# A change to a kernel

A Trainium2 kernel in Tile. Each change is traced through the code before it is run; then its result is given, and at the end why.

## The inputs

From the reference program:

~~~python
D_MODEL = 1024
BATCH = 1
SEQ = 128
DEPTH = 1
DEC_BATCH = 1
DEC_SEQ = 1024
PAST_LEN = 128
GRID_W = 64
N_HEADS_A = 8
DK_A = 64
DV_A = 2 * DK_A
E_A = N_HEADS_A * DV_A
N_HEADS_R = 8
DK_R = 64
DV_R = 2 * DK_R
E_R = N_HEADS_R * DV_R
CHUNK = 128
Q_BLOCK = 128
ROPE_BASE = 10000.0
QA_W = N_HEADS_A * 2 * DK_A
KA_W = N_HEADS_A * 2 * DK_A
VA_W = E_A
ZA_W = E_A
QR_W = N_HEADS_R * DK_R
KR_W = N_HEADS_R * DK_R
VR_W = E_R
ZR_W = E_R
IN_W = QA_W + KA_W + VA_W + ZA_W + QR_W + KR_W + VR_W + ZR_W
IN_SPLITS = (QA_W, QA_W + KA_W, QA_W + KA_W + VA_W, QA_W + KA_W + VA_W + ZA_W,
             QA_W + KA_W + VA_W + ZA_W + QR_W, QA_W + KA_W + VA_W + ZA_W + QR_W + KR_W,
             QA_W + KA_W + VA_W + ZA_W + QR_W + KR_W + VR_W)
DEEPNORM_ALPHA = (2.0 * DEPTH) ** 0.25
DEEPNORM_BETA = (8.0 * DEPTH) ** -0.25
MOD_EPS = 1e-6
LN_EPS = 1e-5
kernel_name = "diff_retention_adaln_prefix_step"
F32 = jnp.float32
_first_inputs = setup_inputs
~~~

The reference program's inputs, by name, type and shape:

~~~text
x_prompt: float32 [1, 128, 1024]
x_sample: float32 [1, 1024, 1024]
cache_attn_k: float32 [1, 1, 128, 8, 128]
cache_attn_v: float32 [1, 1, 128, 8, 128]
state_ret_fwd: float32 [1, 1, 8, 64, 128]
state_ret_bwd: float32 [1, 1, 8, 64, 128]
c: float32 [1, 1024]
c_ctx: float32 [1024]
w_mod: float32 [1, 1024, 3072]
b_mod: float32 [1, 3072]
w_in: float32 [1, 1024, 7168]
lam_params: float32 [1, 4, 64]
subln_g: float32 [1, 128]
ret_decay: float32 [1, 2, 8]
ret_gn_g: float32 [1, 1024]
w_pa: float32 [1, 1024, 1024]
w_pr: float32 [1, 1024, 1024]
w_gate: float32 [1, 1024, 2048]
b_gate: float32 [1, 2048]
w_out: float32 [1, 1024, 1024]
ln_g: float32 [1, 1024]
ln_b: float32 [1, 1024]
~~~

## The kernel

This version passes the check below. Parts that the changes do not touch are left out, as marked.

~~~python
import heapq
import math
from contextlib import ExitStack
import numpy as np
import concourse.bass as bass
import concourse.tile as tile
from concourse import mybir
from concourse._compat import with_exitstack
F32 = mybir.dt.float32
F32R = mybir.dt.float32r
AF = mybir.ActivationFunctionType
ALU = mybir.AluOpType
AX = mybir.AxisListType
PSUM = bass.MemoryType.PSUM
P = 128
D = 1024
KT = D // P
NL = 1024
NT = NL + P
NTILE = NT // P
NH = 8
CW = 384
# ... lines 23 to 32 left out
    def __init__(self):
        self.t = 0.0
        self.e = {"act": 0.0, "dve": 0.0, "pool": 0.0}
        self.q = []
        self.n = 0
        self.banks = {}
        self.pend = {}
        self.ready = {}
    def op(self, eng, cost, after=None):
# ... lines 42 to 100 left out
def hybrid_step(ctx: ExitStack, tc: tile.TileContext, I: dict, O: dict):
    nc = tc.nc
    sch = Sched()
    done = {}
    def mm(out, lhsT, rhs, start, stop):
        n = rhs.free_size()
        sch.t += max(n / 2400, 0.107) if lhsT.dtype == F32R else max(n / 600, 0.214)
        nc.tensor.matmul(out, lhsT=lhsT, rhs=rhs, start=start, stop=stop)
# ... lines 109 to 111 left out
    def act(out, in_, func=AF.Copy, after=None, **kw):
        nc.scalar.activation(out, in_, func, **kw)
        extra = sum(not isinstance(v, (int, float)) for v in kw.values())
        return sch.op("act", 0.06 + out.free_size() / 1200 + 0.09 * extra, after)
    def v_tt(out, a, b, op, after=None):
# ... lines 117 to 122 left out
    def v_stt(out, a, s, b, op0, op1, after=None, **kw):
        nc.vector.scalar_tensor_tensor(out, a, s, b, op0=op0, op1=op1, **kw)
        return sch.op("dve", 0.12 + a.free_size() / 960, after)
    def v_recip(out, a, after=None):
        nc.vector.reciprocal(out, a)
        return sch.op("dve", 0.07 + out.free_size() * 0.00625, after)
    def v_bn(out, a, after=None):
        nc.vector.bn_stats(out, a)
        return sch.op("dve", 0.07 + a.free_size() / 960, after)
    def p_tt(out, a, b, op, after=None):
        nc.gpsimd.tensor_tensor(out, a, b, op=op)
        return sch.op("pool", 0.2 + out.free_size() * (0.17 if op == ALU.pow else 0.00205), after)
    def p_ts(out, a, s1, op0, after=None):
        nc.gpsimd.tensor_scalar(out, a, s1, None, op0=op0)
        return sch.op("pool", 0.2 + out.free_size() * 0.0013, after)
    def hi_of(out, src, after=None):
        return act(out, src, after=after)
    def lo_of(eng, out, src, hi, after=None):
        return (v_tt if eng == "v" else p_tt)(out, src, hi.bitcast(F32), ALU.subtract, after)
    def rstd_of(out, var, eps, after=None):
        f = p_ts(out, var, eps, ALU.add, after)
        return p_tt(out, out, mhalf[:, 0:out.free_size()], ALU.pow, f)
    def dma(out, in_):
        nc.sync.dma_start(out=out, in_=in_)
    Kd = tc.dram_tile((NH, P, 2, 1280), F32, name="Kd")
    Qh = tc.dram_tile((NH, P, NT), F32, name="Qh")
    Ql = tc.dram_tile((NH, P, NT), F32, name="Ql")
    Vd = tc.dram_tile((NH, P, 2, 10, P), F32, name="Vd")
    OAd = tc.dram_tile((2, NH, P, NT), F32, name="OAd")
    ORd = tc.dram_tile((2, NH, P, NT), F32, name="ORd")
# ... lines 153 to 158 left out
    big = ctx.enter_context(tc.tile_pool(name="big", bufs=1))
    wp = ctx.enter_context(tc.tile_pool(name="wp", bufs=2))
    pz = ctx.enter_context(tc.tile_pool(name="pz", bufs=1))
    PS = {}
    def psum_pool(es, tag, bufs):
        pool = es.enter_context(tc.tile_pool(name="ps_" + tag, bufs=bufs, space=PSUM, reuse_waits="tile"))
        PS[tag] = (pool, bufs)
        sch.banks.pop(tag, None)
# ... lines 167 to 175 left out
    Y = big.tile([P, 2, KT, NT], F32R, name="Y")
    ident = const.tile([P, P], F32, name="ident")
    ones = const.tile([P, 2], F32, name="ones")
    mhalf = const.tile([P, 16], F32, name="mhalf")
    bg = const.tile([P, 16], F32, name="bg")
    bm = const.tile([P, 24], F32, name="bm")
    subg = const.tile([P, 1], F32, name="subg")
# ... lines 183 to 200 stand in the diff
                f = hi_of(h, r)
# ... lines 202 to 214 stand in the diff
            if self.kind == "W":
                for c in range(NC):
                    cs = slice(c * CW, (c + 1) * CW)
                    yield room("dn")
                    if self.pre is not None:
# ... lines 220 to 225 stand in the diff
                    tok[0] = self.evac(c, ps[:, :CW])
                    yield 0
            else:
                for i in range(NTILE):
                    ts = slice(i * P, (i + 1) * P)
                    yield room("dn")
# ... lines 232 to 241 stand in the diff
                    yield 0
    def dense(nxt, mark):
        cur = nxt()
        cur.load()
        yield 0
        cur.split("v")
        ahead = nxt()
# ... lines 249 to 268 stand in the diff
        with es:
            xnT = p0.tile([P, KT, NT], F32, name="xnT")
            cond = p0.tile([P, KT, 2], F32, name="cond")
            sc = p0.tile([P, KT, 2], F32, name="sc")
            sh = p0.tile([P, KT, 2], F32, name="sh")
            m1 = p0.tile([P, KT, 2], F32, name="m1")
            def p0x(name):
                return p0.tile([P, D], F32, tag="xt", name=name, bufs=6)
            xt, wm = [], {}
            def load_x(i):
                if i in (6, 7):
                    t = pz.tile([P, NT], F32, tag="o_sb", name="xt", bufs=2)[:, :D]
                elif i == 8:
                    t = wp.tile([P, 1024], F32, tag="raw", name="raw", bufs=3)
                else:
                    t = p0x("xt")
                dma(t, I["x"][i])
                xt.append(t)
            def load_wm(kind, j):
                t = wm[kind, j] = p0x("wm")
# ... lines 289 to 304 left out
            junk = p0.tile([P, D], mybir.dt.bfloat16, name="junk")
# ... lines 306 to 311 left out
            def stats(i):
                st = p0.tile([P, 2, 6], F32, tag="st", name="st", bufs=2)
                for g in range(2):
                    v_bn(st[:, g, :], xt[i][:, g * 512:(g + 1) * 512])
                mv = p0.tile([P, 2], F32, tag="mv", name="mv", bufs=4)
                nc.vector.bn_aggr(mv, st)
                rs = p0.tile([P, 2], F32, tag="rs", name="rs", bufs=4)
                rstd_of(rs[:, 0:1], mv[:, 1:2], MOD_EPS)
                nrm[i] = (mv, rs)
            scb = []
            def cond_rows(r):
                scb.append(p0.tile([P, D], F32, name=f"scb{r}"))
# ... lines 324 to 413 left out
            def k_part(n, k, part):
                hi, lo = vw[n]
                for c in range(NC):
                    ps, cs = acc[n][c][:, :CW], slice(c * CW, (c + 1) * CW)
                    if part == 0:
                        mm(ps, hi[0][:, k, :], Y[:, 0, k, cs], k == 0, False)
                        mm(ps, lo[0][:, k, :], Y[:, 0, k, cs], False, False)
                    else:
                        mm(ps, hi[0][:, k, :], Y[:, 1, k, cs], False, k == KT - 1)
            for k in range(KT - 2):
# ... lines 424 to 427 left out
                if k < 3:
                    for q in range(3 * k, min(3 * k + 3, KT)):
# ... lines 430 to 434 left out
            mod(KT - 1)
        def last_parts(n):
            for k in (KT - 2, KT - 1):
                for part in range(2):
                    k_part(n, k, part)
# ... lines 440 to 445 stand in the diff
        psum_pool(es_ps, "tp", 2)
        R = {}
        P_A = {}
        def r_job(nm, p):
            def evac(c, ps):
                if c == 0:
                    R[nm, p] = P_A["pa"].tile([P, NT], F32, tag=nm, name=nm)
                f = act(R[nm, p][:, c * CW:(c + 1) * CW], ps)
                if c == NC - 1:
                    done[nm, p] = f
                return f
            return Job("W", [I["w_" + nm][p]], y_of, evac,
                       gate=lambda: 0.0 if p == 0 or ("core", 2 * p - 1) in done else None)
# ... lines 459 to 463 left out
        def qk_job(kind, h):
            k = kind == "k"
            st = {}
            def evac(c, ps):
                n = min(CW, NL - c * CW)
                cs = slice(c * CW, c * CW + n)
                sch.guard("rt", 1 if c == 0 else 2)
                if c == 0:
                    st["h"] = P_A["pa"].tile([P, NT], F32R, tag="qkh", name="qkh")
                    st["l"] = P_A["pa"].tile([P, NT], F32R, tag="qkl", name="qkl")
                hh, ll = st["h"], st["l"]
                sw = pz.tile([P, CW], F32, tag="tz", name="sw", bufs=2)
                rt = P_A["pa"].tile([P, CW], F32, tag="rt", name="rt", bufs=2)
                nc.vector.stream_shuffle(sw[:, :n], ps[:, :n], SWAP)
                f1 = sch.op("dve", 0.07 + n / 960)
                f2 = v_tt(rt[:, :n], ps[:, :n], P_A["rc"][:, cs], ALU.mult)
                if n < CW:
                    f2 = max(f2, act(rt[:, n:], ps[:, n:]))
                    if k:
                        dma(O["nk"][h], rt[:, n:])
                f3 = p_tt(sw[:, :n], sw[:, :n], P_A["rsn"][:, cs], ALU.mult, f1)
                f3 = p_tt(rt[:, :n], rt[:, :n], sw[:, :n], ALU.add, max(f2, f3))
                def fin():
                    ca = slice(c * CW, (c + 1) * CW)
                    if k:
                        f = hi_of(hh[:, ca], rt)
                        lo_of("p", ll[:, ca], rt, hh[:, ca], f)
                    else:
                        f = act(hh[:, ca], rt, scale=0.125)
                        v_stt(ll[:, ca], rt, 0.125, hh[:, ca].bitcast(F32), ALU.mult, ALU.subtract, f)
                    if c == NC - 1:
                        hb, lb = hh.bitcast(F32), ll.bitcast(F32)
                        if k:
                            k_parts(lambda r, m: Kd[h, r, m, P:], hb, lb)
                        else:
                            dma(Qh[h], hb)
                            dma(Ql[h], lb)
                sch.later(f3, fin, "rt")
                return f2
            return Job("W", [I["w_ka" if k else "w_qa"][h]], y_of, evac)
# ... lines 504 to 514 left out
        pa = es.enter_context(tc.tile_pool(name="pa", bufs=1, reuse_waits="tile"))
        pw2 = es.enter_context(tc.tile_pool(name="pw2", bufs=1, reuse_waits="tile"))
# ... lines 517 to 524 left out
        def decays():
# ... lines 526 to 533 left out
            kx = pa.tile([P, 16], F32, name="kx")
# ... lines 535 to 544 left out
            sm = pa.tile([P, 2], F32, name="lsm")
# ... lines 546 to 585 left out
        def cache():
            ts = {}
            for n, nm in enumerate(("ck", "cv")):
                ts[nm] = pa.tile([P, NTILE * P], F32, tag=f"KD{n}", name="cache")
                dma(ts[nm][:, :NH * P], I[nm].rearrange("p h c -> p (h c)"))
            yield sch.t + 8.0
            for nm in ("ck", "cv"):
                t = ts[nm][:, :NH * P]
                hh = pa.tile([P, NL], F32, tag="QD", name="ch")
                ll = pa.tile([P, NL], F32, tag="SS", name="cl")
                f = hi_of(hh.bitcast(F32R), t)
                yield f
                f = p_tt(ll.bitcast(F32R), t, hh, ALU.subtract, f)
                hb = hh.rearrange("p (h c) -> p h c", h=NH)
                lb = ll.rearrange("p (h c) -> p h c", h=NH)
                if nm == "ck":
                    kd = Kd.rearrange("h p m c -> p m h c")
                    k_parts(lambda r, m: kd[r, m, :, 0:P], hb, lb)
                else:
                    vd = Vd.rearrange("h p s i d -> p s i h d")
# ... lines 606 to 627 stand in the diff
                    R["vr", p] = pa.tile([P, NTILE, 256], F32, tag="vr", name="vr")
                f = act(R["vr", p][:, i, :], ps)
                if i == NTILE - 1:
                    done["vr", p] = f
                return f
            return Job("V", [I["w_vr"][p, 0], I["w_vr"][p, 1]], y_of, evac, pool2=pw2)
# ... lines 634 to 636 left out
        def load_s0(h):
            if h < NH:
                S0[h] = pa.tile([P, P], F32, tag="s0", name="s0", bufs=2)
                dma(S0[h], I["s0"][h])
        def core():
# ... lines 642 to 644 left out
            for p in range(4):
                yield lambda: done.get(("vr", p))
# ... lines 647 to 650 left out
                KD = [pa.tile([P, NTILE, 2, 64], F32, tag=f"KD{e}", name="KD") for e in range(2)]
# ... lines 652 to 662 left out
                for e in range(2):
# ... lines 664 to 666 left out
                    QD = pa.tile([P, NL], F32, tag="QD", name="QD")
# ... lines 668 to 672 left out
                    SS = pa.tile([P, NCH, P], F32, tag="SS", name="SS")
# ... lines 674 to 695 left out
                    mv = pa.tile([P, NTILE, 2], F32, tag="mvr", name="mvr")
                    def inner(g0, gn):
                        ips, tok = psum("a", (P, 4, P))
                        for i in range(gn):
                            ts = slice((g0 + i) * P, (g0 + i + 1) * P)
# ... lines 701 to 704 left out
                    def outp(g0, gn, t, _):
# ... lines 706 to 713 left out
                        for i in range(gn):
                            v_bn(stt[:, g0 + i, :], ops[:, i, :], f)
                            nc.vector.bn_aggr(mv[:, g0 + i, :], stt[:, g0 + i:g0 + i + 1, :])
                            f2 = sch.op("dve", 0.08)
# ... lines 718 to 731 left out
                    f = rstd_of(rstd, mv[:, :, 1], LN_EPS, f)
                    normed = [None]
                    def norm():
                        for c in range(NTILE):
                            normed[0] = v_ts(osb[:, c, :], osb[:, c, :], mv[:, c, 0:1], rstd[:, c:c + 1],
# ... lines 737 to 739 left out
                    on = pz.tile([P, NT], F32, tag="o_sb", name="on", bufs=2)
# ... lines 741 to 745 left out
                        tok[0] = act(on[:, g0 * P:(g0 + gn) * P].rearrange("p (c i) -> p c i", i=P), tp[:, :gn],
                                     scale=gng[:, h:h + 1])
                    dma(ONd[h], on)
                    done["core", h] = tok[0]
        jobs = []
        for p in range(4):
# ... lines 752 to 758 stand in the diff
            if c == NC - 1:
                done["A"] = True
            return f
        jobs[-1].evac = last_evac
        todo.extend(jobs)
        dma(rc, I["rope_c"])
        dma(rsn, I["rope_s"])
# ... lines 766 to 768 left out
        sch.run([core(), stream], lambda: "A" in done and ("core", NH - 1) in done)
        sch.flush()
        es.close()
        es_ps.close()
    def gate_out(c, ps, o, dst, h):
        cs = slice(c * CW, (c + 1) * CW)
        sch.guard("silu", 1)
        sch.guard("tz", 2)
        tz = pz.tile([P, CW], F32, tag="tz", name="tz", bufs=2)
        hh = pz.tile([P, CW], F32R, tag="goh", name="goh", bufs=2)
        zc = hh.bitcast(F32)
        f = act(tz, ps, AF.Tanh, scale=0.5)
        if sch.e["dve"] <= f:
            f2 = f3 = v_stt(tz, tz, 1.0, ps, ALU.add, ALU.mult, f)
        else:
            f2, f3 = act(zc, ps), None
        def silu():
            f = f3 or v_stt(tz, tz, 1.0, zc, ALU.add, ALU.mult, f2)
            sch.later(p_tt(tz, tz, o, ALU.mult, f), fin, "tz")
        sch.later(f2, silu, "silu")
        def fin():
            ll = pz.tile([P, CW], F32R, tag="gol", name="gol", bufs=2)
            f = hi_of(hh, tz)
            lo_of("p", ll, tz, hh, f)
            dma(dst[0, h, :, cs], hh.bitcast(F32))
            dma(dst[1, h, :, cs], ll.bitcast(F32))
            if c == NC - 1:
                done["gate_out", h, dst is OAd] = True
        return f2
    def phase_b():
# ... lines 799 to 812 stand in the diff
            t = Vt[h, 3] = pb.tile([P, 2, 1, P], F32R, tag="Vp", name="Vp", bufs=2)
            dma(t.bitcast(F32), Vd[h, :, :, 9:10])
        def load_q(h, c):
            n = 256 if c < 4 else P
            cs = slice(c * 256, c * 256 + n)
            a = pb.tile([P, 2, 256], F32R, tag="QH", name="QH", bufs=2)
            b = pb.tile([P, 256], F32R, tag="QL", name="QL", bufs=2)
            src = Qh[h].rearrange("(m p) t -> p m t", m=2)
            for r in range(2):
                dma(a[r * 64:(r + 1) * 64, :, :n].bitcast(F32), src[:, :, cs])
            dma(b[:, :n].bitcast(F32), Ql[h, :, cs])
            Qt[h, c] = (a, b)
        seq = [(h, c) for h in range(NH) for c in range(5)]
        def softmax_stream():
            n = 0
            yield sch.t + 8.0
            for si, (h, c) in enumerate(seq):
                if c == 0:
# ... lines 831 to 837 stand in the diff
                lat = c < 4
                w = 1152 if lat else P
                for t in range(2 if lat else 1):
                    yield lambda: 0.0 if state["tp"] >= n - 4 and state["fin"] >= n - 1 else None
                    qs = slice(t * P, (t + 1) * P)
                    E = [pb.tile([P, 1152], F32, tag=f"E{m}", name="E", bufs=5 - 3 * m) for m in range(2)]
                    s = pb.tile([P, 2], F32, tag="s", name="s", bufs=3)
                    nm = pb.tile([P, 2], F32, tag="nm", name="nm", bufs=3)
                    def fin(E=E, s=s, w=w, e2=eps[h][:, 2 * c + t:2 * c + t + 1]):
                        r = pb.tile([P, 2], F32, tag="r", name="r", bufs=3)
                        v_recip(r[:, 0:1], s[:, 1:2])
                        v_stt(r[:, 1:2], s[:, 0:1], nlam, r[:, 0:1], ALU.mult, ALU.mult)
# ... lines 850 to 854 left out
                        f2 = v_stt(E[0][:, :n], E[1][:, :n], r[:, 1:2], E[0][:, :n], ALU.mult, ALU.add)
                        W.append([E[0], max(f, f2)])
                        v_stt(e2, s[:, 0:1], LN_EPS, s[:, 0:1], ALU.mult, ALU.mult)
                        state["fin"] += 1
                    for m in range(2):
# ... lines 860 to 862 left out
                        nb, kw, k0 = (3, CW, 0) if lat else (1, P, 1152)
                        for b in range(nb):
                            mm(ps[:, b, :kw], QH[:, m, qs], K[:, m, k0 + b * CW:k0 + b * CW + kw], True, False)
                        for b in range(nb):
                            mm(ps[:, b, :kw], QL[mr, qs], K[mr, m, k0 + b * CW:k0 + b * CW + kw], False, True)
                        nc.vector.tensor_reduce(nm[:, m:m + 1], ps[:, :nb, :kw], axis=AX.XY, op=ALU.max, negate=True)
                        f = sch.op("dve", 0.07 + nb * kw / 960)
                        def exps(m=m, ps=ps[:, :nb, :kw], tok=tok, f=f, E=E, s=s, nm=nm, fin=fin, nb=nb, kw=kw):
                            tok[0] = act(E[m][:, :nb * kw].rearrange("p (b k) -> p b k", b=nb), ps, AF.Exp, after=f,
                                         bias=nm[:, m:m + 1], accum_out=s[:, m:m + 1])
                            if m:
# ... lines 874 to 879 stand in the diff
            f = v_tt(rs, ms[0], eps[h], ALU.add)
            yield p_tt(rs, rs, mhalf[:, :NTILE], ALU.pow, f)
            yield room("tp")
            tp, tok = psum("tp")
            tpose(tp[0:NTILE, :P], rs)
            rt = pb.tile([NTILE, P], F32, tag="rst", name="rst")
            tok[0] = act(rt, tp[0:NTILE, :P])
            dma(RSd[h], rt)
            rb = []
            for c in range(NC):
                rb.append(pb.tile([P, CW], F32, tag="rec", name="rb", bufs=2))
                dma(rb[c], RSd[h, 3 * c:3 * c + 3].rearrange("t q -> (t q)").partition_broadcast(P))
                if c:
                    yield sch.t + (4.0 if c == 1 else 0.5)
                    for d in (c - 1, c) if c == 2 else (c - 1,):
                        if d == 2:
                            yield sch.t + 3.5
                        cs = slice(d * CW, (d + 1) * CW)
                        f = p_tt(o_sb[:, cs], o_sb[:, cs], rb[d], ALU.mult)
            OS[h] = o_sb
            done["attn", h] = f
        def pv_stream():
# ... lines 902 to 905 left out
            for h in range(NH):
# ... lines 907 to 912 left out
                for c in range(5):
                    lat = c < 4
                    nq = 2 if lat else 1
                    need = used + nq
                    yield lambda: W[need - 1][1] if len(W) >= need else None
                    ws = [x[0] for x in W[used:need]]
# ... lines 919 to 923 left out
                    def pv(g):
                        for kt, hi, lo in g[0]:
                            V, vk = (Vt[h, kt // 3], kt % 3) if lat else (Vt[h, 3], 0)
# ... lines 927 to 933 left out
                    for g in groups:
# ... lines 935 to 939 left out
                        hi = pb.tile([P, 2, 256], F32R, tag="wTh", name="wTh", bufs=2)
# ... lines 941 to 961 left out
                    cs = slice(c * 256, c * 256 + n)
# ... lines 963 to 977 left out
        def z_job(h):
            def evac(c, ps):
                return gate_out(c, ps, OS[h][:, c * CW:(c + 1) * CW], OAd, h)
            return Job("W", [I["w_za"][h]], y_of, evac, gate=lambda: done.get(("attn", h)))
        def zr_job(h):
            t = {}
            def pre(c):
                t[c] = pz.tile([P, CW], F32, tag="gt", name="gt", bufs=2)
                dma(t[c], ONd[h, :, c * CW:(c + 1) * CW])
            def evac(c, ps):
                return gate_out(c, ps, t[c], ORd, h)
            return Job("W", [I["w_zr"][h]], y_of, evac, pre=pre)
        def g_job(j):
            def evac(c, ps):
                t = pz.tile([P, CW], F32, tag="gt", name="gt", bufs=2)
                f = act(t, ps, AF.Tanh, scale=0.5, bias=bg[:, j:j + 1])
                dma(Gd[j, :, c * CW:(c + 1) * CW], t)
                return f
            return Job("W", [I["w_gate"][j]], y_of, evac)
        D_ = {}
        def merge_in(kind, j, c):
            if c == NC:
                j, c = j + 1, 0
            if j == KT:
                kind, j = kind + 1, 0
            if kind == 2 or (kind, j, c) in D_:
                return
            cs = slice(c * CW, (c + 1) * CW)
            g = pz.tile([P, CW], F32, tag="gt", name="gt", bufs=2)
            dma(g, Gd[8 + j if kind == 0 else j, :, cs])
            if kind == 0:
                D_[kind, j, c] = g
            else:
                m = pz.tile([P, CW], F32, tag="tz", name="tz", bufs=2)
                dma(m, Td[j, :, cs])
                D_[kind, j, c] = g, m
        def pr_job(j):
            def pre(c):
                merge_in(0, j, c)
                if c:
                    dma(Y[:, c - 1, j, :].bitcast(F32), OAd[c - 1, j])
            def evac(c, ps):
                t = D_[0, j, c]
                f = v_stt(t, t, 1.0, ps, ALU.add, ALU.mult)
# ... lines 1022 to 1028 stand in the diff
            else:
                r = wp.tile([P, 1024], F32, tag="raw", name="raw", bufs=3)
            dma(r, I["w_out"][n // 4, n % 4])
            D_["wo", n] = r
        def w_out_split(n):
            g, k2 = divmod(n, 4)
            r3 = D_.pop(("wo", n)).rearrange("p (k c) -> p k c", k=2)
            hs = Y[:, 0, 2 * k2:2 * k2 + 2, g * 512:(g + 1) * 512]
            ls = Y[:, 1, 2 * k2:2 * k2 + 2, g * 512:(g + 1) * 512]
            f = hi_of(hs, r3)
            lo_of("v" if n % 2 else "p", ls, r3, hs, f)
        def pa_job(j):
            def pre(c):
                merge_in(1, j, c)
                if j == KT - 1 and c == 0:
# ... lines 1044 to 1056 stand in the diff
                        w_out_split(n)
                    for n in range(5, 8):
                        w_out_load(n)
                return f
            return Job("W", [I["w_pa"][j]], y_of, evac, pre=pre)
        gates = list(range(16))
        zs = list(range(NH))
        zrs = list(range(NH))
# ... lines 1065 to 1071 stand in the diff
                return g_job(gates.pop(0))
            free = len(gates) - (0 if "B" in done else spare)
            if free > 0 and len(gates) > 2 * len(zrs) + 6:
                return g_job(gates.pop(0))
            if zrs:
                return zr_job(zrs.pop(0))
            if free > 0:
                return g_job(gates.pop(0))
            if zs:
                return z_job(zs.pop(0))
            if gates:
                return g_job(gates.pop(0))
            if prs:
                return pr_job(prs.pop(0))
            if pas:
# ... lines 1087 to 1092 stand in the diff
        psum_pool(es, "S", 1)
        psum_pool(es, "o", 1)
        load_k(0)
        load_q(0, 0)
        sch.run([softmax_stream(), pv_stream(), stream], lambda: "B" in done)
        es.close()
# ... lines 1099 to 1113 stand in the diff
            scb = [pz.tile([P, NT], F32, tag="o_sb", name="o_sb", bufs=2) for _ in range(2)]
            junk = pd.tile([P, D], F32, tag="gl", name="junk", bufs=1)
            for r in range(2):
                dma(scb[r][:, :D], I["cond_rows"][r].partition_broadcast(P))
            yield sch.t + 4.0
# ... lines 1119 to 1131 stand in the diff
            yield f
# ... lines 1133 to 1139 stand in the diff
            dma(gl, gated[0:8].rearrange("t d -> (t d)").partition_broadcast(P))
            for nm in ("ln_g", "ln_b"):
                t = D_[nm] = pz.tile([P, NT], F32, tag="o_sb", name="o_sb", bufs=2)
                dma(t[:, :D], I[nm].partition_broadcast(P))
        sch.run([x_loads(), ada_gate(), stream], lambda: "D" in done)
        sch.flush()
        for n in range(4, 8):
            w_out_split(n)
        lng, lnb = D_["ln_g"][:, :D], D_["ln_b"][:, :D]
        def out_stream():
            for i in range(NTILE):
                ts = slice(i * P, (i + 1) * P)
                sch.guard("y", 2)
                y = pd.tile([P, D], F32, tag="y", name="y", bufs=2)
                xt = wp.tile([P, 1024], F32, tag="raw", name="raw", bufs=3)
                dma(xt, I["x"][i])
                gl = D_["gl"]
# ... lines 1157 to 1179 stand in the diff
                        gs = slice(g * 512, (g + 1) * 512)
                        v_stt(y[:, gs], y[:, gs], mv[:, 0:1], lng[:, gs], ALU.subtract, ALU.mult)
                        v_stt(y[:, gs], y[:, gs], rs, lnb[:, gs], ALU.mult, ALU.add)
                        dma(O["y"][i, :, gs], y[:, gs])
                sch.later(f, fin, "y")
            done["E"] = True
# ... lines 1186 to 1191 stand in the diff
        later_jobs = next(b)
        stream = dense(lambda: todo.pop(0) if todo else later_jobs(), "D")
        phase_a()
        for _ in b:
            pass
def _constants():
# ... lines 1198 to 1279 left out
    nv = r["out_nv"].reshape(1, 1, P, NH, P)
    st = r["out_st"]
# ... lines 1282 to 1289 left out
~~~

## The check

Each version is built for the chip and then run in the instruction-level simulator with its race detector on. The run must end, and the outputs must be finite and agree with the reference within bounds. A version can fail by a data race, a semaphore race, a deadlock, NaN or inf, wrong values, a read of memory that it has not written, or a refusal by the build. The simulator fills memory that was never written with NaN and refuses most reads of bytes that still belong to an earlier tile. Tile gives a tile its slot at its first write; tiles of one tag take their slots in the order in which the code first writes them, while other ready work may be reordered; a deadlock over slots is found when the kernel is built.

## Change 1, to the kernel above

~~~diff
--- before.py
+++ after.py
@@ -183,18 +183,21 @@
     gng = const.tile([P, NH], F32, name="gng")
     nlam = const.tile([P, 1], F32, name="nlam")
     class Job:
-        def __init__(self, kind, srcs, rhs, evac, gate=None, pool2=None, pre=None):
+        def __init__(self, kind, srcs, rhs, evac, gate=None, pool2=None, pre=None, need=None):
             self.kind, self.srcs, self.rhs, self.evac = kind, srcs, rhs, evac
             self.gate, self.pool2, self.pre = gate, pool2, pre
             self.raw, self.hi, self.lo = [], [], []
             self.ready = 0.0
+            self.both = pool2 is wp
+            self.need = need
         def load(self):
             for s in self.srcs:
                 r = wp.tile([P, 1024], F32, tag="raw", name="raw", bufs=3)
                 dma(r, s)
                 self.raw.append(r)
         def split(self, eng="p"):
-            for i, r in enumerate(self.raw):
+            for r in self.raw[len(self.hi):]:
+                i = len(self.hi)
                 pool = self.pool2 if i else wp
                 h = pool.tile([P, 1024], F32R, tag="whi", name="whi")
                 l = pool.tile([P, 1024], F32R, tag="wlo", name="wlo")
@@ -202,13 +205,15 @@
                 self.ready = lo_of(eng, l, r, h, f)
                 self.hi.append(h)
                 self.lo.append(l)
+                if self.both:
+                    break
         def views(self):
             n = KT if self.kind == "W" else 4
             return [[t.rearrange("p (k c) -> p k c", k=n) for t in x] for x in (self.hi, self.lo)]
         def k_step(self, ps, hi, lo, k, cs):
-            mm(ps, hi[0][:, k, :], self.rhs()[:, 0, k, cs], k == 0, False)
-            mm(ps, hi[0][:, k, :], self.rhs()[:, 1, k, cs], False, False)
-            mm(ps, lo[0][:, k, :], self.rhs()[:, 0, k, cs], False, k == KT - 1)
+            mm(ps, hi[0][:, k, :], self.rhs(k)[:, 0, cs], k == 0, False)
+            mm(ps, hi[0][:, k, :], self.rhs(k)[:, 1, cs], False, False)
+            mm(ps, lo[0][:, k, :], self.rhs(k)[:, 0, cs], False, k == KT - 1)
         def run(self):
             yield self.ready
             hi, lo = self.views()
@@ -220,6 +225,8 @@
                         self.pre(c)
                     ps, tok = psum("dn")
                     for k in range(KT):
+                        if self.need is not None and c == 0:
+                            yield self.need(k)
                         self.k_step(ps[:, :CW], hi, lo, k, cs)
                         if k < KT - 1:
                             yield 0
@@ -232,10 +239,10 @@
                     ps, tok = psum("dn")
                     for k in range(KT):
                         h, l = hi[k // 4][:, k % 4, :], lo[k // 4][:, k % 4, :]
-                        r = self.rhs()
-                        mm(ps[:, :256], r[:, 0, k, ts], h, k == 0, False)
-                        mm(ps[:, :256], r[:, 0, k, ts], l, False, False)
-                        mm(ps[:, :256], r[:, 1, k, ts], h, False, k == KT - 1)
+                        r = self.rhs(k)
+                        mm(ps[:, :256], r[:, 0, ts], h, k == 0, False)
+                        mm(ps[:, :256], r[:, 0, ts], l, False, False)
+                        mm(ps[:, :256], r[:, 1, ts], h, False, k == KT - 1)
                         if k % 2 and k < KT - 1:
                             yield 0
                     tok[0] = self.evac(i, ps[:, :256])
@@ -249,20 +256,22 @@
         ahead.load()
         yield 0
         while cur is not None:
-            if ahead is not None:
+            if ahead is not None and not cur.both:
                 ahead.split()
-                after = nxt()
-                if after is not None:
-                    after.load()
-            else:
-                after = None
+            after = nxt() if ahead is not None else None
+            if after is not None:
+                after.load()
             if cur.gate is not None:
                 yield cur.gate
+            if cur.both:
+                cur.split()
             yield from cur.run()
+            if ahead is not None and cur.both:
+                ahead.split()
             cur, ahead = ahead, after
         done[mark] = True
-    def y_of():
-        return Y
+    def y_of(k):
+        return Y[:, :, k, :]
     def phase_h(first):
         es = ExitStack()
         p0 = es.enter_context(tc.tile_pool(name="p0", bufs=1, reuse_waits="tile"))
@@ -440,6 +449,23 @@
             for c in range(NC):
                 first[n].evac(c, acc[n][c][:, :CW])
         return last_parts
+    def v_job(p, pool2):
+        def evac(i, ps):
+            hh = pz.tile([P, CW], F32R, tag="goh", name="vh", bufs=2)[:, :256].rearrange("p (h d) -> p h d", h=2)
+            ll = pz.tile([P, CW], F32R, tag="gol", name="vl", bufs=2)[:, :256].rearrange("p (h d) -> p h d", h=2)
+            p2 = ps.rearrange("p (h d) -> p h d", h=2)
+            f = hi_of(hh, p2)
+            f = lo_of("v", ll, p2, hh, f)
+            if i == NTILE - 1:
+                nv = pz.tile([P, CW], F32, tag="gt", name="nv", bufs=2)[:, :256]
+                f = max(f, act(nv, ps))
+                dma(O["nv"][:, p * 256:(p + 1) * 256], nv)
+                done["v", p] = True
+            vd = Vd.rearrange("h p s i d -> p s i h d")
+            dma(vd[:, 0, 1 + i, 2 * p:2 * p + 2], hh.bitcast(F32))
+            dma(vd[:, 1, 1 + i, 2 * p:2 * p + 2], ll.bitcast(F32))
+            return f
+        return Job("V", [I["w_va"][p, 0], I["w_va"][p, 1]], y_of, evac, pool2=pool2)
     def phase_a():
         es_ps = ExitStack()
         psum_pool(es_ps, "a", 4)
@@ -606,22 +632,6 @@
                     dma(vd[:, 0, 0], hb)
                     dma(vd[:, 1, 0], lb)
                 yield f + 3.0
-        def v_job(p):
-            def evac(i, ps):
-                hh = pz.tile([P, CW], F32R, tag="goh", name="vh", bufs=2)[:, :256].rearrange("p (h d) -> p h d", h=2)
-                ll = pz.tile([P, CW], F32R, tag="gol", name="vl", bufs=2)[:, :256].rearrange("p (h d) -> p h d", h=2)
-                p2 = ps.rearrange("p (h d) -> p h d", h=2)
-                f = hi_of(hh, p2)
-                f = lo_of("v", ll, p2, hh, f)
-                if i == NTILE - 1:
-                    nv = pa.tile([P, 256], F32, tag="nv", name="nv")
-                    f = max(f, act(nv, ps))
-                    dma(O["nv"][:, p * 256:(p + 1) * 256], nv)
-                vd = Vd.rearrange("h p s i d -> p s i h d")
-                dma(vd[:, 0, 1 + i, 2 * p:2 * p + 2], hh.bitcast(F32))
-                dma(vd[:, 1, 1 + i, 2 * p:2 * p + 2], ll.bitcast(F32))
-                return f
-            return Job("V", [I["w_va"][p, 0], I["w_va"][p, 1]], y_of, evac, pool2=pw2)
         def vr_job(p):
             def evac(i, ps):
                 if i == 0:
@@ -752,7 +762,8 @@
             if p:
                 jobs += [r_job("qr", p), r_job("kr", p)]
             jobs += [vr_job(p), qk_job("k", 2 * p)] if p else [vr_job(0)]
-            jobs += [qk_job("q", 2 * p), qk_job("k", 2 * p + 1), v_job(p), qk_job("q", 2 * p + 1)]
+            jobs += [qk_job("q", 2 * p), qk_job("k", 2 * p + 1)]
+            jobs += [qk_job("q", 2 * p + 1)] if p > 1 else [v_job(p, pw2), qk_job("q", 2 * p + 1)]
         last = jobs[-1].evac
         def last_evac(c, ps):
             f = last(c, ps)
@@ -799,14 +810,25 @@
         Kt, Vt, Qt, OS, eps = {}, {}, {}, {}, {}
         W = []
         state = {"tp": 0, "fin": 0}
+        X = {}
+        def load_x(k):
+            for s in range(2):
+                dma(X[k][:, s, :].bitcast(F32), ORd[s, k])
+            done["x", k] = sch.t + 6.0
         def load_k(h):
-            t = pb.tile([P, 2, 1280], F32R, tag="K", name="K", bufs=2)
-            dma(t.bitcast(F32), Kd[h])
-            Kt[h] = t
+            t = kx.tile([P, 2, 1280], F32R, tag="K", name="K", bufs=2)
+            if h < NH:
+                dma(t.bitcast(F32), Kd[h])
+                Kt[h] = t
+            else:
+                X[h - NH] = t[:, :, :NT]
+                if ("gate_out", h - NH, False) in done:
+                    load_x(h - NH)
         vseq = [(h, g) for h in range(NH) for g in range(3)]
         def load_v():
             if vseq:
                 h, g = vseq.pop(0)
+                assert ("v", h // 2) in done
                 t = Vt[h, g] = pb.tile([P, 2, 3, P], F32R, tag="V", name="V", bufs=4)
                 dma(t.bitcast(F32), Vd[h, :, :, 3 * g:3 * g + 3])
         def load_vp(h):
@@ -831,7 +853,7 @@
                     eps[h] = pb.tile([P, NTILE], F32, tag="eps", name="eps", bufs=3)
                 if si + 1 < len(seq):
                     load_q(*seq[si + 1])
-                if c == 1 and h + 1 < NH:
+                if c == 1:
                     load_k(h + 1)
                 K = Kt[h]
                 QH, QL = Qt[h, c]
@@ -874,6 +896,7 @@
                                 sch.later(tok[0], fin)
                         sch.later(f, exps)
                     n += 1
+            load_k(NH + 1)
         def rms(h, o_sb, ms):
             yield lambda: ms[1] if len(ms) == 2 else None
             rs = pb.tile([P, NTILE], F32, tag="rs", name="rs", bufs=2)
@@ -1022,7 +1045,8 @@
                 dma(Td[j, :, c * CW:(c + 1) * CW], t)
                 merge_in(0, j, c + 1)
                 return f
-            return Job("W", [I["w_pr"][j]], lambda: D_["X"], evac, pre=pre)
+            return Job("W", [I["w_pr"][j]], lambda k: X[k], evac, pre=pre,
+                       need=lambda k: lambda: done.get(("x", k)))
         def w_out_load(n):
             if n in (3, 4):
                 r = D_["pd"].tile([P, D], F32, tag="y", name="wo", bufs=2)
@@ -1044,13 +1068,12 @@
                     for n in range(5):
                         w_out_load(n)
             def evac(c, ps):
-                X = D_["X"]
                 cs = slice(c * CW, (c + 1) * CW)
                 tr, tm = D_[1, j, c]
                 f = v_stt(tr, tr, 1.0, ps, ALU.add, ALU.mult)
                 v_tt(tr, tr, tm, ALU.add)
-                f2 = hi_of(X[:, 0, j, cs], tr, sch.e["dve"] + 0.15)
-                lo_of("v", X[:, 1, j, cs], tr, X[:, 0, j, cs], f2)
+                f2 = hi_of(X[j][:, 0, cs], tr, sch.e["dve"] + 0.15)
+                lo_of("v", X[j][:, 1, cs], tr, X[j][:, 0, cs], f2)
                 merge_in(1, j, c + 1)
                 if j == KT - 1 and c == 1:
                     for n in range(4):
@@ -1065,7 +1088,10 @@
         prs = list(range(8))
         pas = list(range(8))
         spare = 2
+        late_v = [2, 3]
         def nxt():
+            if late_v and len(gates) <= (13,11,)[-len(late_v)]:
+                return v_job(late_v.pop(0), wp)
             if zs and ("z", zs[0]) in done:
                 return z_job(zs.pop(0))
             if len(gates) > 14:
@@ -1087,6 +1113,8 @@
                 return pa_job(pas.pop(0))
             return None
         yield nxt
+        es_k = ExitStack()
+        kx = es_k.enter_context(tc.tile_pool(name="kx", bufs=1, reuse_waits="tile"))
         es = ExitStack()
         pb = es.enter_context(tc.tile_pool(name="pb", bufs=1, reuse_waits="tile"))
         psum_pool(es, "tp", 2)
@@ -1099,15 +1127,16 @@
         es_d = ExitStack()
         pd = es_d.enter_context(tc.tile_pool(name="pd", bufs=1, reuse_waits="tile"))
         D_["pd"] = pd
-        X = D_["X"] = pd.tile([P, 2, KT, NT], F32R, name="X")
+        for k in range(2, KT):
+            X[k] = pd.tile([P, 2, NT], F32R, name=f"X{k}")
         psum_pool(es_d, "tp", 2)
         psum_pool(es_d, "e", 4)
         def x_loads():
             for k in range(KT):
-                yield lambda: 0.0 if ("gate_out", k, False) in done else None
-                for s in range(2):
-                    dma(X[:, s, k, :].bitcast(F32), ORd[s, k])
-                yield sch.t + 4.5
+                if ("x", k) not in done:
+                    yield lambda: 0.0 if ("gate_out", k, False) in done else None
+                    load_x(k)
+                    yield sch.t + 3.6
         def ada_gate():
             yield lambda: 0.0 if ("gate_out", NH - 1, True) in done else None
             yield sch.t + 5.0
@@ -1119,13 +1148,19 @@
             for r in range(2):
                 f = act(junk, scb[r][:, :D], AF.Tanh, scale=0.5)
                 v_stt(scb[r][:, :D], junk, 1.0, scb[r][:, :D], ALU.add, ALU.mult, f)
-            gc = pd.tile([P, 2, KT], F32, name="gc")
-            for j in range(KT):
-                w = pd.tile([P, D], F32, tag="y", name="gw", bufs=2)
-                dma(w, I["w_adag"][j])
-                yield sch.t + 4.0
+            gc = pz.tile([P, CW], F32R, tag="gol", name="gc", bufs=2).bitcast(F32)[:, :2 * KT]
+            gc = gc.rearrange("p (r j) -> p r j", r=2)
+            ws = []
+            for j in range(KT + 1):
+                if j < KT:
+                    ws.append(pd.tile([P, D], F32, tag="y", name="gw", bufs=2))
+                    dma(ws[j], I["w_adag"][j])
+                    yield sch.t + 4.0
+                if j == 0:
+                    continue
+                j -= 1
                 for r in range(2):
-                    v_stt(junk, w, 0.5, scb[r][:, :D], ALU.mult, ALU.mult, accum_out=gc[:, r, j:j + 1])
+                    v_stt(junk, ws[j], 0.5, scb[r][:, :D], ALU.mult, ALU.mult, accum_out=gc[:, r, j:j + 1])
                     yield sch.t + 2.0
             for r in range(2):
                 f = v_tt(gc[:, r, :], gc[:, r, :], bm[:, 16:24], ALU.add)
@@ -1133,7 +1168,7 @@
             yield room("tp")
             tp, tok = psum("tp")
             tpose(tp[0:16, :P], gc.rearrange("p r j -> p (r j)"))
-            gt = pd.tile([16, P], F32, name="gtr")
+            gt = pz.tile([P, CW], F32R, tag="goh", name="gtr", bufs=2).bitcast(F32)[0:16, :P]
             tok[0] = act(gt, tp[0:16, :P])
             dma(gated, gt)
             gl = D_["gl"] = pd.tile([P, D], F32, tag="gl", name="gl", bufs=1)
@@ -1157,23 +1192,22 @@
                 if i == NTILE - 1:
                     gl = wp.tile([P, 1024], F32, tag="raw", name="raw", bufs=3)
                     dma(gl, gated[8:16].rearrange("t d -> (t d)").partition_broadcast(P))
-                st = pd.tile([P, 2, 6], F32, tag="st", name="st", bufs=2)
+                sm = pz.tile([P, CW], F32R, tag="gol", name="sm", bufs=2).bitcast(F32)
+                st, mv, rs = sm[:, 0:12].rearrange("p (g s) -> p g s", g=2), sm[:, 12:14], sm[:, 14:15]
                 for g in range(2):
                     gs = slice(g * 512, (g + 1) * 512)
                     yield room("e")
                     ps, tok = psum("e")
                     for k in range(KT):
-                        mm(ps, X[:, 0, k, ts], Y[:, 0, k, gs], k == 0, False)
-                        mm(ps, X[:, 0, k, ts], Y[:, 1, k, gs], False, False)
-                        mm(ps, X[:, 1, k, ts], Y[:, 0, k, gs], False, k == KT - 1)
+                        mm(ps, X[k][:, 0, ts], Y[:, 0, k, gs], k == 0, False)
+                        mm(ps, X[k][:, 0, ts], Y[:, 1, k, gs], False, False)
+                        mm(ps, X[k][:, 1, ts], Y[:, 0, k, gs], False, k == KT - 1)
                         if k % 2:
                             yield 0
                     tok[0] = v_tt(y[:, gs], ps, gl[:, gs], ALU.mult)
                     v_stt(y[:, gs], xt[:, gs], ALPHA, y[:, gs], ALU.mult, ALU.add)
                     f = v_bn(st[:, g, :], y[:, gs])
-                mv = pd.tile([P, 2], F32, tag="mv", name="mv", bufs=2)
                 nc.vector.bn_aggr(mv, st)
-                rs = pd.tile([P, 1], F32, tag="rs", name="rs", bufs=2)
                 f = rstd_of(rs, mv[:, 1:2], LN_EPS, f + 0.1)
                 def fin(i=i, y=y, mv=mv, rs=rs):
                     for g in range(2):
@@ -1186,6 +1220,7 @@
         sch.run([out_stream()], lambda: "E" in done)
         sch.flush()
         es_d.close()
+        es_k.close()
     todo = []
     with tc.manual_schedule():
         b = phase_b()
~~~

### Trace

1. Hunks in order.
   - `Job.__init__`: new `need`, and `both = pool2 is wp`.
   - `split`: resumes at `len(self.hi)`, and stops after one source when `both`.
   - `k_step`/`run`: `rhs` becomes `rhs(k)`, and `need(k)` is yielded at c == 0.
   - `dense`: reordered splits for `both`.
   - `y_of(k)`: returns `Y[:, :, k, :]`.
   - `v_job`: moved out of `phase_a`; `nv` goes to pz tag "gt"; `done["v", p]` is set.
   - Job list: only p = 0, 1 keep V jobs in phase A.
   - `phase_b`: dict `X`, `load_x`, K tiles in pool `kx`, `load_k(8)` and `load_k(9)` giving X[0] and X[1], an assert in `load_v`.
   - `pr_job`/`pa_job`: per-k X. `nxt`: `late_v`.
   - `pd`: X[2..7]; gc, gtr, st, mv and rs move to pz "gol"/"goh"; ada loop pipelined.
   - `es_k.close()` at the end.

2. Do the raw slots (3) survive a late V job?
   - Take J0 current and V next, with raws J0 = s0, V0 = s1, V1 = s2. J0 was split before V was loaded.
   - Iteration cur = J0: `ahead.split()` reads V0 and breaks; `after.load()` (job G) takes s0, already read.
   - Iteration cur = V: `ahead.split()` is skipped, and the next `after.load()` takes s1, whose reads (V0) are emitted. V1 in s2 is untouched. Then `cur.split()` reads V1.
   - No write waits for a read that is emitted later.

3. The whi/wlo slots, two each in wp.
   - V's first half takes the slot of the job before J0, whose matmuls are emitted.
   - V's second half is split after `yield from cur.run()` of J0 has finished, so it takes J0's slot.
   - G is split after V's run, by `if ahead is not None and cur.both: ahead.split()`. In the next iteration G is current and already split.
   - `i = len(self.hi)` gives 0 then 1, so `views()` has both halves in order. For a pw2 job there is no break, and i = 0, 1 as before.

4. Two `both` jobs in a row would need four raws. Can that happen?
   - `(13,11)[-len(late_v)]` is 13 while two remain, then 11.
   - gates goes 16, 15, 14 through `len(gates) > 14`. At 14, `14 > 2*len(zrs)+6` first holds at zrs = 3, so five zr jobs run, then g leaves 13, and v 2 is returned.
   - Next 13 > 12 gives g (12); then zr leaves zrs = 2; 12 > 10 gives g (11); then v 3.
   - Even if z jobs intervene, two gate jobs lie between, so the case is excluded.

5. Is Vd for heads 4 to 7 written before it is read?
   - `done["v", p]` is set at i = 8, and the two Vd DMAs follow in the same call with no yield. A load traced after the flag is therefore traced after all writes.
   - `assert ("v", h // 2) in done` guards `load_v`. v 2 is roughly the ninth job of the later stream, some 90 to 120 us of TensorE work. Head 4's first load comes after nearly three heads of 9 query tiles.
   - By the cost model a query tile needs over 2 us of exp alone, plus scores, 9 transposes and PV. Nearly three heads with dense work interleaved leave room, though the exact time is not computable from what is printed.
   - `load_vp` has no assert and its calls are left out. It reads tile index 9, written at i = 8. With two "Vp" slots it can hardly run more than about a head ahead.

6. Pool tags touched by a late V job.
   - `vh`/`vl` use goh/gol and `nv` uses gt, two slots each. Could a deferred `silu` or `fin` of `gate_out` still hold one, untraced?
   - By step 4 a g job precedes each V job on the simple path. That is over 11 us, and `sch.later` callbacks become due within a few.
   - All of `v_job`'s reads are emitted in the same call, so it leaves nothing pending. The nv shape [128, 256] lies inside the 384-wide slot.

7. The K slots as X.
   - At head 7, c = 1, `load_k(8)` takes the slot of K for head 6, all of whose score matmuls are traced. `X[0] = t[:, :, :NT]` covers 1152 of 1280 columns.
   - `load_x(0)` writes both planes if zr 0 is finished; otherwise `x_loads` does so.
   - `load_k(9)` follows the final matmuls of head 7 in the same resume, so K 7's reads are traced before X[1]'s first write. Since pv needs that last tile's softmax, "B" cannot be set before X[1] exists.
   - Columns 1152 to 1279 are never read as X.

8. `pr_job` reads X[k] only after `need(k)`. `done["x", k]` is set by `load_x` after both DMAs are traced. X[2..7] may not exist while phase B ends, but the lambda returns None first and X[k] is looked up afterwards. For c = 1, 2 all k are loaded. The partial accumulation keeps its own "dn" bank during the wait. `x_loads` loops over all k not done, so no need goes unmet.

9. Later X users: `pa_job` writes `X[j][:, 0, cs]` and `[:, 1, cs]` after all pr jobs, reading Y, which the pr `pre` filled from OAd. V jobs that need the old Y come before any pr. out_stream reads `X[k][:, 0, ts]` for all k, written for every c.

10. Pool nesting: kx opens before pb, pb closes, pd opens and closes, kx closes. Last in, first out; X[0] and X[1] live until the end.

11. Space in the last phase, bytes per partition.
    - const: 512 + 32 + 64 + 64 + 96 + 32 + 32 + 32 = 864. Y: 73728.
    - wp: 3·4096 + 4·4096 = 28672. pz: 2·4608 + 4·2·1536 = 21504.
    - kx: 2·10240 = 20480. pd: 6·9216 + 2·4096 + 4096 = 67584.
    - The sum is 212832. The Trainium skill's SBUF page gives about 208 KiB usable, which this sum nearly fills.
    - Tags in left-out lines could add to it. The printed sum fits, and would not with gc, gtr, st, mv and rs still in pd.

12. Small tiles in pz.
    - ada_gate starts after `("gate_out", 7, True)`, so no gate_out tile is pending in gol or goh. gc has 16 fp32 columns, all written by `accum_out` before the add.
    - In the ws loop, at j = 2, ws[2] takes ws[0]'s slot, whose reads were traced at j = 1. At j = 8 only ws[7] is computed. All eight columns are covered.
    - out_stream's `sm` has st in 0:12, mv in 12:14 and rs in 14:15, disjoint. Its two slots rotate with y under `sch.guard("y", 2)`, so `fin(i-2)` is traced before sm(i) is written.
    - GpSimd touches only SBUF here.

13. Phase A's tail: the last job is still q of head 7, so `last_evac` sets "A". The gates on ("core", 2p-1) wait for core, which depends on vr, not on V.

14. Weighing: no fault was followed to an end. The riskiest access is the reuse of K slots as X, closed by `need=lambda k: lambda: done.get(("x", k))`. What remains is the timing behind the assert, the unseen `load_vp` call and a nearly full SBUF. The forecast is a pass.

Verdict before the run: it passes the check (chance of passing: 80 in 100).

### Result

The version passed the check.

## Why change 1 passed

A near version read memory that it had not written, or went out of bounds:

~~~text
RuntimeError: Attempt to read data for sbuf tensor X_14574 (id: 1788) accessed memory that's potentially conflicting with
  - V_13450 (line 819, id: 1643)
~~~

From that version to this one (the hunks that bear on the fault; 15 others are left out):

~~~diff
--- before.py
+++ after.py
@@ -190,4 +190,5 @@
             self.ready = 0.0
             self.both = pool2 is wp
+            self.need = need
         def load(self):
             for s in self.srcs:
@@ -225,4 +226,6 @@
                     ps, tok = psum("dn")
                     for k in range(KT):
+                        if self.need is not None and c == 0:
+                            yield self.need(k)
                         self.k_step(ps[:, :CW], hi, lo, k, cs)
                         if k < KT - 1:
@@ -808,8 +811,18 @@
         W = []
         state = {"tp": 0, "fin": 0}
+        X = {}
+        def load_x(k):
+            for s in range(2):
+                dma(X[k][:, s, :].bitcast(F32), ORd[s, k])
+            done["x", k] = sch.t + 6.0
         def load_k(h):
-            t = pb.tile([P, 2, 1280], F32R, tag="K", name="K", bufs=2)
-            dma(t.bitcast(F32), Kd[h])
-            Kt[h] = t
+            t = kx.tile([P, 2, 1280], F32R, tag="K", name="K", bufs=2)
+            if h < NH:
+                dma(t.bitcast(F32), Kd[h])
+                Kt[h] = t
+            else:
+                X[h - NH] = t[:, :, :NT]
+                if ("gate_out", h - NH, False) in done:
+                    load_x(h - NH)
         vseq = [(h, g) for h in range(NH) for g in range(3)]
         def load_v():
@@ -1032,5 +1046,6 @@
                 merge_in(0, j, c + 1)
                 return f
-            return Job("W", [I["w_pr"][j]], lambda: D_["X"], evac, pre=pre)
+            return Job("W", [I["w_pr"][j]], lambda k: X[k], evac, pre=pre,
+                       need=lambda k: lambda: done.get(("x", k)))
         def w_out_load(n):
             if n in (3, 4):
@@ -1074,8 +1088,8 @@
         prs = list(range(8))
         pas = list(range(8))
-        spare = 1
-        late_v = [3]
+        spare = 2
+        late_v = [2, 3]
         def nxt():
-            if late_v and len(gates) <= (13,)[-len(late_v)]:
+            if late_v and len(gates) <= (13,11,)[-len(late_v)]:
                 return v_job(late_v.pop(0), wp)
             if zs and ("z", zs[0]) in done:
@@ -1112,13 +1128,14 @@
         pd = es_d.enter_context(tc.tile_pool(name="pd", bufs=1, reuse_waits="tile"))
         D_["pd"] = pd
-        X = D_["X"] = pd.tile([P, 2, KT, NT], F32R, name="X")
+        for k in range(2, KT):
+            X[k] = pd.tile([P, 2, NT], F32R, name=f"X{k}")
         psum_pool(es_d, "tp", 2)
         psum_pool(es_d, "e", 4)
         def x_loads():
             for k in range(KT):
-                yield lambda: 0.0 if ("gate_out", k, False) in done else None
-                for s in range(2):
-                    dma(X[:, s, k, :].bitcast(F32), ORd[s, k])
-                yield sch.t + 4.5
+                if ("x", k) not in done:
+                    yield lambda: 0.0 if ("gate_out", k, False) in done else None
+                    load_x(k)
+                    yield sch.t + 3.6
         def ada_gate():
             yield lambda: 0.0 if ("gate_out", NH - 1, True) in done else None
~~~

The weakest place is the first projection job reading X before its loads have been issued. In the near version X was one `pd` tile, `pr_job` used `lambda: D_["X"]`, and `k_step` had no gate. `x_loads` issued one k, then waited `sch.t + 4.5`, while one k step costs about 0.5 us by `mm`'s model. A matmul could therefore be emitted before the DMA for its k. Its bytes then still belonged to phase B's closed pool, and the message says so: a read of `X_14574` conflicting with `V_13450`. The rule comes from the check: most reads of bytes still owned by an earlier tile are refused. That the reader was a `pr_job` matmul is likely, since the message names tiles, not instructions.

In the passing version, `need=lambda k: lambda: done.get(("x", k))` with `yield self.need(k)` holds back each k of the first column block. `load_x` sets that key after both DMAs are issued, so Tile sees write before read.

The original kernel had no gate either. Only work placed ahead of the projections protected it, likely including the two gate jobs held by `spare = 2`; the near version held one.

On a chip. No chip run of this version is shown, and a pass in the simulator leaves that open.

The trace in hindsight. Step 8 decided it: the key is set only after both loads are traced, and c = 1, 2 follow c = 0. The recounts agree: 212832 bytes against about 208 KiB, late V jobs at 13 and 11 gates, five zr jobs before the first. Step 5 rested on estimated timing and on a left-out `load_vp` call; step 11 on possible unseen tags; step 4 on an unseen setter of `("z", ...)`. The pass settles for this build that the assert held and the space sufficed.

To carry over. When a producer stream and a consumer stream are paced only by modelled time, check that each consumer step waits on a flag set after its own load is issued, above all when the filler work between them is reduced.
